# A change to a kernel

A Trainium2 kernel in raw Bass. Each change is traced through the code before it is run; then its result is given, and at the end why.

## The inputs

From the reference program:

~~~python
D_MODEL = 1024
BATCH = 1
SEQ = 256
DEPTH = 1
D_MIX = D_MODEL
HEAD_DIM = 64
D_RWKV = D_MIX // 2
D_NSA = D_MIX - D_RWKV
RWKV_HEADS = D_RWKV // HEAD_DIM
NSA_Q_HEADS = D_NSA // HEAD_DIM
NSA_KV_HEADS = 2
NSA_GROUP = NSA_Q_HEADS // NSA_KV_HEADS
D_KV = NSA_KV_HEADS * HEAD_DIM
LORA_W = 64
LORA_A = 64
LORA_G = 128
RWKV_SIZES = (D_RWKV, D_RWKV, D_RWKV, LORA_W, LORA_A, LORA_G)
N_RWKV_COLS = sum(RWKV_SIZES)
CMP_BLOCK = 32
CMP_STRIDE = 16
CMP_HIDDEN = 256
SEL_BLOCK = 64
SEL_TOPK = 16
WINDOW = 512
Q_BLOCK = 128
NSA_SIZES = (D_NSA, D_KV, D_KV, D_KV, D_KV, D_KV, D_KV, 3 * NSA_Q_HEADS)
N_NSA_COLS = sum(NSA_SIZES)
N_IN = N_RWKV_COLS + N_NSA_COLS
D_FF = -(-8 * D_MODEL // (3 * 256)) * 256
NORM_EPS = 1e-6
GN_EPS = 64e-5
NEG = -1e30
BIG = 1e30
DEPTH_2 = 2
EPS = 1e-6
BLOCK_Q = 128
D_FF_2 = 2816
GLA_HEADS = 4
GLA_DK = 64
GLA_DV = 128
GLA_GATE_RANK = 16
GLA_GATE_NORMALIZER = 16.0
GLA_CHUNK = 64
FOX_HEADS = 8
FOX_DH = 64
DSA_HEADS = 16
DSA_DH = 64
def setup_inputs(seed=0):
    out = dict(first_inputs(seed))
    for name, value in second_inputs(seed + 1).items():
        if name != "x":
            out[name + "_2"] = value
    return out
def setup_inputs(seed=0):
    import zlib
    import numpy as np
    out = dict(_drawn_inputs(seed))
    spreads = {}
    factors = {'rwkv_k_k': 2.725,
     'rwkv_lnx_w': 2.933,
     'rwkv_lnx_b': 4.095,
     'nsa_pe_k': 5.528,
     'gla_b_gate_2': 5.475,
     'gla_norm_g_2': 3.893,
     'mla_kv_norm_g_2': 8.0,
     'final_norm_g_2': 2.73}
    for name, (base, spread) in spreads.items():
        noise = np.random.default_rng([zlib.crc32(name.encode()), seed]).standard_normal(out[name].shape)
        drawn = base * np.exp(spread * noise) if base else spread * noise
        out[name] = __import__('jax').numpy.asarray(drawn.astype(out[name].dtype))
    for name, factor in factors.items():
        out[name] = (out[name] * factor).astype(out[name].dtype)
    return out
~~~

## The kernel

This version passes the check below. Parts that the changes do not touch are left out, as marked.

~~~python
from contextlib import ExitStack
import numpy as np
import concourse.bass as bass
from concourse import mybir
F32 = mybir.dt.float32
F32R = mybir.dt.float32r
U8 = mybir.dt.uint8
ALU = mybir.AluOpType
ACT = mybir.ActivationFunctionType
AX = mybir.AxisListType
P = 128
T, D = 256, 1024
# ... lines 13 to 15 left out
HD = 64
# ... lines 17 to 19 left out
LEVELS = 7
# ... lines 21 to 30 left out
CONSTS = [("ident", P), ("neg_half", 2 * 16), ("gain_c", 10 * KC),
          ("mu", 14), ("w0", 4), ("a0", 4), ("k_k", 4), ("k_a", 4), ("r_k", 4), ("lnx_w", 4), ("lnx_b", 4),
          ("gla_b", 2), ("gla_norm", 1), ("fox_b", 1), ("kv_norm", 2), ("q_scale", 4),
          ("reverse", P), ("pair_ones", P), ("ones", P), ("w2", 512), ("a2", 512), ("g2", 512), ("gate_w", KC * 24),
# ... lines 35 to 42 left out
MASKS = 512 + 2 * LEVELS * P
IN_ITEMS = ([("col", 0), ("col", 1)] + [("col", b) for b in range(2, 6)] + [("zw", j) for j in range(4)]
            + [("za", j) for j in range(4)] + [("g", j) for j in range(4)] + [("col", b) for b in range(6, 22)]
            + [("tok", 0), ("tok", 1), ("gate", 0)])
EVEN_ITEMS = ([("small", 0)] + [("col", b) for b in range(4)] + [("gz", 0), ("gz", 1)]
              + [("tok", t, n) for n in range(3) for t in range(TT)] + [("col", b) for b in range(12, 24)])
GLA_AFTER = {("col", 12): 0, ("col", 13): 1, ("col", 14): 2}
# ... lines 50 to 61 left out
def build(nc, x_in, wstream, gains, consts_in, masks_in, scratch, out):
    ctx = ExitStack()
    with ctx:
        at = {}
        def sb(name, shape, dt=F32):
            at[name] = nc.sbuf_base
            return ctx.enter_context(nc.sbuf_tensor(name, shape, dt))
        def over(name, shape, under, skip=0):
            return nc.alloc_sbuf_tensor_at(name, shape, F32R, offset=at[under] + 4 * skip)
        names = ("x0_loaded x1_loaded first_loaded consts_loaded masks_loaded masks_ready gain0 gain1 land0 land1 "
# ... lines 72 to 78 stand in the diff
                 "gates_ready gates_ps gate_tok S_ps max_ready p_ready pT_ps npT_ev pT_ev0 pT_ev1 o_ps o_ready oT_ps gk_ab gk_cs "
                 "gla_k go_ready f_ps gla_ready c_ss c_rs c_n c_ps c_ev w_ps w_ev dbias_ready idx_ps idx_relu idx_acc sel_ready t5_ps t5_sb t5_out "
                 "t5_in stored").split()
        s = {n: ctx.enter_context(nc.semaphore(n)) for n in names}
        x = sb("x", [P, TT, D])
# ... lines 84 to 92 left out
        msk = sb("msk", [P, MASKS], U8)
        small = sb("small", [P, 256])
        WK = 20480
        wk = sb("wk", [P, WK])
        ps = [ctx.enter_context(nc.psum_tensor(f"ps{i}", [P, 512], F32)) for i in range(8)]
        def C(name, lo=0, hi=None):
            o, n = COL[name]
            return cst[:, o + lo:o + (n if hi is None else hi)]
        def W(off, *shape):
            n = int(np.prod(shape))
            a = wk[:, off:off + n]
            if len(shape) == 2:
                a = a.rearrange("p (a b) -> p a b", b=shape[1])
            if len(shape) == 3:
                a = a.rearrange("p (a b c) -> p a b c", b=shape[1], c=shape[2])
            return a
# ... lines 109 to 132 left out
        pr, pk, pv = W(0, 4, T), W(1024, 4, T), W(2048, 4, T)
        gg, kk, kp = W(3072, 4, T), W(4096, 4, T), W(1024, 4, T)
        sgm, agm = xn[:, 0, :].rearrange("p (a b) -> p a b", b=T), xn[:, 1, :].rearrange("p (a b) -> p a b", b=T)
        ytok = W(5120, TT, 512)
        tmp = W(5120, 4, T)
# ... lines 138 to 143 left out
        raw = W(14336, 4, 257)
        Pb = W(16384, 2, 512)
        csp = W(16384, 4, T)
        lora = W(17408, 2, T)
# ... lines 148 to 152 left out
        vtok = [W(17920, 512), W(5632, 512)]
        A_PAIRS = {("tok", 0): 0, ("tok", 1): 1, ("gate", 0): 2}
        A_COMPRESS = {1: 3, 7: 4, 13: 5, 19: 6, 25: 7}
        bktok = yT[:, 4:8, :].rearrange("p (w c) n -> p w (c n)", w=2)
# ... lines 157 to 162 stand in the diff
        hid = sb("hid", [P, 2, 2, 48])
        kcT = sb("kcT", [P, 2, 16])
        vc = sb("vc", [16, 2, HD])
        gtok = sb("gtok", [P, TT, 24])
# ... lines 167 to 180 left out
        def att_units(kind):
            units = []
            for t in range(TT):
                K, tk = P * (t + 1), slice(t * P, (t + 1) * P)
                if kind == "nsa":
                    for b in range(3):
                        for h in range(8):
                            g, slope = h // 4, 2.0 ** -(h + 1)
                            u = dict(q=qT[:, h % 4, tk], scale=slope)
# ... lines 190 to 197 left out
                if kind == "fox":
                    for h in range(8):
                        units.insert(2 * h + t, dict(
                            q=fqT[:, h // 2, tk], k=fkT[h // 4][:, h // 2 % 2, h % 2, 0:K], K=K, scale=1.0,
                            v=[evtok[:, kt, 512 + h * HD:512 + (h + 1) * HD] for kt in range(t + 1)],
                            dist=fbias[t][:, h, :]))
                if kind == "dsa":
                    for h in range(16):
                        units.append(dict(q=oqT[:, h // 2, tk], k=khT[h % 2][:, h // 2, 0:K], K=K, scale=1.0,
# ... lines 207 to 245 left out
        USED = {"in": [{"col": [it[1]], "tok": [22, 23] if it[1] else []}.get(it[0], []) for it in IN_ITEMS],
                "even": [[] for _ in EVEN_ITEMS], "odd": [[] for _ in ODD_ITEMS]}
        LOOK = {"in": 3, "even": 6, "odd": 6}
        for n, it in enumerate(EVEN_ITEMS):
            if it[0] == "col":
# ... lines 251 to 253 left out
        for n, it in enumerate(ODD_ITEMS):
# ... lines 255 to 266 left out
        for k, items in (("in", IN_ITEMS), ("even", EVEN_ITEMS), ("odd", ODD_ITEMS)):
            for n in range(len(items)):
                late = n - {"in": len(items), "even": EVEN_ITEMS.index(("col", 12)), "odd": ODD_ITEMS.index(("q", 4))}[k]
# ... lines 270 to 272 left out
        def fox_steps(it):
            if it[0] == "col" and it[1] >= FOX_FROM:
# ... lines 275 to 277 left out
        PIECES = [[(0, 1, 3, 0), (1, 1, 6, 5), None], [("heads", 4, 7, 7), ("heads", 6, 8, 7), None],
# ... lines 279 to 297 left out
        @block.sync
        def _(sp):
            for t in range(TT):
                sp.dma_start(x[:, t, :], x_in[t * P:(t + 1) * P, :]).then_inc(s[f"x{t}_loaded"], 16)
            for i in range(RING):
# ... lines 303 to 309 stand in the diff
                    sp.wait_ge(s[f"free{j}"], r + 1)
                    sp.dma_start(ring[:, j, :],
                                 wstream[bass.ds(r * RING + (RING + j), 1)].rearrange("a p n -> p (a n)")
                                 ).then_inc(s[f"land{j}"], 16)
            for i in range(RING * (rounds + 1), NSLOTS):
                sp.wait_ge(s[f"free{i % RING}"], i // RING)
                sp.dma_start(ring[:, i % RING, :], wstream[i]).then_inc(s[f"land{i % RING}"], 16)
            for t in range(TT):
                for half in range(2):
                    sp.wait_ge(s[("out0_ready", "out1_ready")[t]], half + 1)
                    sp.dma_start(out[t * P:(t + 1) * P, half * 512:(half + 1) * 512],
                                 x[:, t, half * 512:(half + 1) * 512]).then_inc(s["stored"], 16)
            sp.wait_ge(s["stored"], 16 * 2 * TT)
# ... lines 323 to 325 left out
        def _(pe):
            def land(i):
                pe.wait_ge(s[f"land{i % RING}"], 16 * (i // RING + 1))
            def mm(o, l, r, start=True, stop=True):
                return pe.matmul(o, l, r, start=start, stop=stop, skip_group_check=True)
# ... lines 331 to 438 left out
            def piece(o, j):
# ... lines 440 to 442 left out
                if o == 1:
                    if j == 0:
                        pe.wait_ge(s["item_ev"], IB["even"] + EVEN_ITEMS.index(("col", 11 + 1)))
# ... lines 446 to 452 left out
                if o == 2:
                    pe.wait_ge(s["item_ev"], IB["odd"] + len(ODD_ITEMS))
# ... lines 455 to 511 left out
            def item(q):
                if BANK_BEFORE[q]:
                    pe.wait_ge(s["item_ev"], BANK_BEFORE[q])
# ... lines 515 to 540 left out
            def freed(n, i):
                pe.wait_ge(s["item_ps"], n)
                pe.sem_inc(s[f"free{i % RING}"], 1)
            def w_in():
                b = BASE["w_in"]
                for n, it in enumerate(IN_ITEMS):
                    q = IB["in"] + n
                    bank = item(q)
                    if it[0] == "col":
                        last = col_split("in", bank, it[1], None if n else 0)
                    elif it[0] in ("zw", "za", "g"):
                        if it == ("zw", 0):
                            pe.wait_ge(s["consts_loaded"], 16)
                            pe.wait_ge(s["lora_in"], 3)
# ... lines 555 to 560 left out
                        for k in range(KC):
                            for m, (a, p) in enumerate(PASSES):
                                last = mm(bank[0:24, 0:T], w_gate[a][:, 24 * k:24 * k + 24], uT_r[p][:, k, :],
                                          k == 0 and m == 0, k == KC - 1 and m == 2)
                    last.then_inc(s["item_ps"], 1)
# ... lines 566 to 575 stand in the diff
                            last = mm(ps[2 + c // 2][:, (c % 2) * T:(c % 2 + 1) * T], C("pair_ones"), tmp[:, c, :])
                        last.then_inc(s["bon_ps"], 1)
                    if it == ("col", 16):
                        pe.wait_ge(s["shift_ready"], 14)
                        for t in range(TT):
                            rwkv_tok(ps[t], pv, t)
# ... lines 582 to 587 left out
            def rwkv_A(p):
                t, c, k = p // 4, p % 4, p // 2
                tk = slice(t * P, (t + 1) * P)
# ... lines 591 to 596 left out
                rows_ = [slice(HD * h, HD * (h + 1)) for h in range(2)]
# ... lines 598 to 729 left out
            def gla_T(t):
                pe.wait_ge(s["yn_ready"], 2 + t + 1)
                pe.wait_ge(s["item_ev"], IB["even"] + len(EVEN_ITEMS) - 2 + t)
# ... lines 733 to 735 left out
            def compress():
                b = BASE["cmp_w1"]
                pe.wait_ge(s["cmp_z"], 2)
                pe.wait_ge(s["item_ev"], IB["in"] + len(IN_ITEMS))
# ... lines 740 to 776 left out
            def fox(i):
                units, b = UN["fox"], UB["fox"]
                n = len(units)
                if i < n:
                    u, a = b + i, units[i]
                    pe.wait_ge(s["item_ev"], IB["even"] + EVEN_ITEMS.index(("col", 13 + 2 * (i // 4))) + 1)
# ... lines 783 to 805 left out
            def dsa(i):
                units, b = UN["dsa"], UB["dsa"]
                n = len(units)
                if i < n:
                    u, a = b + i, units[i]
                    if i < 16:
                        pe.wait_ge(s["item_ev"], IB["odd"] + ODD_ITEMS.index(("kh", i // 2)) + 1)
# ... lines 813 to 833 left out
            def even_in():
                b = BASE["even_in"]
                for n, it in enumerate(EVEN_ITEMS):
# ... lines 837 to 844 left out
                    elif it[0] == "gz":
                        if it[1] == 0:
                            pe.wait_ge(s["item_ev"], IB["even"] + 1)
# ... lines 848 to 854 left out
                    last.then_inc(s["item_ps"], 1)
# ... lines 856 to 887 left out
            def gla(stage):
# ... lines 889 to 894 left out
                if stage == 1:
                    pe.wait_ge(s["item_ev"], IB["even"] + EVEN_ITEMS.index(("col", 12)))
# ... lines 897 to 905 left out
            def odd_in():
                b = BASE["odd_in"]
                b_ukv = BASE["uk_uv"]
                def idx(m):
# ... lines 910 to 912 left out
                    if m == 0:
                        pe.wait_ge(s["item_ev"], IB["odd"] + ODD_ITEMS.index(("qi", 3)) + 1)
                    mm(ps[m % 2][:, 0:P * (t + 1)], qiT[:, h // 2, t * P:(t + 1) * P],
                       kiT[:, h % 2, 0:P * (t + 1)]).then_inc(s["idx_ps"], 1)
                for n, it in enumerate(ODD_ITEMS):
# ... lines 918 to 954 left out
                    last.then_inc(s["item_ps"], 1)
# ... lines 956 to 961 left out
                    if it == ("qi", 0):
                        pe.wait_ge(s["item_ev"], IB["odd"] + ODD_ITEMS.index(("small", 0)) + 1)
# ... lines 964 to 1002 left out
        def _(act):
            cnt = {}
            def A(ins, name="a_step", n=1):
                cnt[name] = cnt.get(name, 0) + n
                ins.then_inc(s[name], n)
                act.wait_ge(s[name], cnt[name])
# ... lines 1009 to 1019 left out
            def split_hi(n, t):
                for c in range(KC):
                    if c % 4 == 0 or t and c % 2 == 0:
                        act.wait_ge(s["xT_ps"], 6 * TN[n] + (2 + c // 2 if t else c // 4) + 1)
                    act.mul(uT_r[0][:, c, t * P:(t + 1) * P], xT_at(n, t, c), gain_c(n, c)).then_inc(s["uT_hi"], 1)
# ... lines 1025 to 1066 left out
            def ffn(f, norm):
# ... lines 1068 to 1093 left out
                step(0)
                step(1)
                with act.Fori(0, 4 * LOOPS, 4) as r:
                    for j in range(4):
                        step(2 + j, r, r * 4)
# ... lines 1099 to 1104 stand in the diff
                    bank = ps[ITEM_BANK[q]][:, 0:T]
                    name, j = it
# ... lines 1107 to 1113 stand in the diff
                        if j == 1:
                            act.wait_ge(s["shift_ready"], 2)
                            A(act.activation(td[0:64, :], lora[0:64, 0, :], ACT.Tanh), "lora_in")
                            A(act.copy(td[64:128, :], lora[64:128, 0, :]), "lora_in")
# ... lines 1118 to 1125 stand in the diff
                        A(act.mul(qT[:, j - 14, :], bank, C("q_scale", j - 14, j - 13)), "item_ev")
                    elif name == "col" and j in (18, 19):
                        z = (zk, zv)[j - 18]
                        for g in range(2):
                            for par in range(2):
                                ins = act.copy(z[par * HD:(par + 1) * HD, g, :], bank[g * HD:(g + 1) * HD, par:T:2])
                                A(ins, "item_ev" if (g, par) == (1, 1) else "a_step")
                        act.copy(z[:, 2, 0:16], C(("pe_k", "pe_v")[j - 18])).then_inc(s["cmp_z"], 1)
                    elif name == "col" and j in (20, 21):
                        for g in range(2):
                            r = slice(g * HD, (g + 1) * HD)
                            A(act.copy((ksT, kwT)[j - 20][r, g, :], bank[r, :]), "item_ev" if g else "a_step")
                    elif name == "tok":
                        A(act.copy(vsw[:, j, :], bank), "item_ev")
                    else:
# ... lines 1141 to 1147 stand in the diff
                            act.wait_ge(s["tok_ps"], t + 1)
                            A(act.copy(vtok[t], ps[t][:, :]), "tok_ev")
                    if name == "col" and 14 <= j < 18:
                        if j == 14:
                            act.wait_ge(s["csm_ready"], 1)
# ... lines 1153 to 1156 left out
            def decays(c):
                for t in range(TT):
                    tk = slice(t * P, (t + 1) * P)
                    i = 2 * c + t
                    for o, src, sc, b0 in ((E1, cs, -DECAY, 32), (E2, cs, DECAY, 40), (E3, csp, -DECAY, 32)):
                        act.activation(o[:, c, tk], src[:, c, tk], ACT.Exp, scale=sc,
                                       bias=small[:, b0 + i:b0 + i + 1]).then_inc(s["e_ready"], 1)
                if c == 3:
                    act.activation(small[:, 48:52], small[:, 52:56], ACT.Exp, scale=-DECAY).then_inc(s["e_ready"], 1)
# ... lines 1166 to 1205 left out
            def nsa(i):
                units = UN["nsa"]
                n = len(units)
                if 1 <= i < n + 1:
# ... lines 1210 to 1215 left out
                    act.activation(nPp[:, u % 3, 0:a["K"]], nSS[:, u % 3, 0:a["K"]], ACT.Exp, scale=-1.0,
                                   bias=nmax[:, u % 4:u % 4 + 1],
# ... lines 1218 to 1279 left out
            def fox(i):
                units, b = UN["fox"], UB["fox"]
                n = len(units)
                if 1 <= i < n + 1:
# ... lines 1284 to 1287 left out
                    act.activation(fPp[:, u % 3, 0:a["K"]], fSS[:, u % 3, 0:a["K"]], ACT.Exp, scale=-1.0,
                                   bias=nmax[:, u % 4:u % 4 + 1],
# ... lines 1290 to 1296 left out
            def dsa(i):
                units, b = UN["dsa"], UB["dsa"]
                n = len(units)
                if 1 <= i < n + 1:
# ... lines 1301 to 1306 left out
                    act.activation(fPp[:, u % 3, 0:a["K"]], fSS[:, u % 3, 0:a["K"]], ACT.Exp, scale=-1.0,
                                   bias=nmax[:, u % 4:u % 4 + 1],
# ... lines 1309 to 1315 left out
            def even_in():
                for n, it in enumerate(EVEN_ITEMS):
# ... lines 1318 to 1321 left out
                    act.wait_ge(s["item_ps"], q + 1)
# ... lines 1323 to 1372 left out
            def gla_decays():
                act.wait_ge(s["gk_cs"], 1)
                for c in range(2):
                    for t in range(TT):
                        tk = slice(t * P, (t + 1) * P)
                        i = 2 * c + t
                        act.activation(gE1[:, c, tk], gcs[:, c, tk], ACT.Exp, scale=1 / 16.0,
                                       bias=small[:, 64 + i:65 + i]).then_inc(s["e_ready"], 1)
                        act.activation(gE2[:, c, tk], gcs[:, c, tk], ACT.Exp, scale=-1 / 16.0,
                                       bias=small[:, 72 + i:73 + i]).then_inc(s["e_ready"], 1)
                act.activation(small[:, 80:82], small[:, 84:86], ACT.Exp, scale=1 / 16.0).then_inc(s["e_ready"], 1)
# ... lines 1384 to 1390 left out
            def odd_in():
                for n, it in enumerate(ODD_ITEMS):
# ... lines 1393 to 1406 left out
                    act.wait_ge(s["item_ps"], q + 1)
# ... lines 1408 to 1436 left out
                    if it == ("qi", 3):
                        act.wait_ge(s["c_ps"], 1)
                        for c in range(2):
                            A(act.mul(cT[:, c, :], ps[3][:, c * T:(c + 1) * T], C("kv_norm", c, c + 1)),
# ... lines 1441 to 1476 left out
            for half in range(2):
                hs = slice(half * 512, (half + 1) * 512)
                act.wait_ge(s["rstd_ready"], 2 * 9 + 2)
                act.wait_ge(s["xg_ready"], half + 1)
                act.mul(x[:, 1, hs], xn[:, 1, hs], rstd(9)[:, 1:2]).then_inc(s["out1_ready"], 1)
        @block.gpsimd
        def _(gp):
            cnt = {}
            def G(ins, name="g_step"):
                cnt[name] = cnt.get(name, 0) + 1
                ins.then_inc(s[name], 1)
                gp.wait_ge(s[name], cnt[name])
            def rsqrt(o, i, scale, eps, name):
                n = i.shape[1]
                G(gp.tensor_scalar(o, i, scale, eps, ALU.mult, ALU.add))
                G(gp.tensor_tensor(o, o, C("neg_half", 0, n), ALU.pow), name)
            def norm(n):
                o = rstd(n)
                gp.wait_ge(s["ss_ready"], SQ0[n] + 1)
                rsqrt(o[:, 0:1], ss[0], 1.0, 1e-6, "rstd_ready")
                gp.wait_ge(s["ss_ready"], SQ0[n] + 2)
                if SQ_PARTS[n] == 2:
                    rsqrt(o[:, 1:2], ss[1], 1.0, 1e-6, "rstd_ready")
                else:
                    G(gp.tensor_scalar(small[:, 9:10], ss[1], 1.0, 1e-6, ALU.mult, ALU.add))
                    gp.wait_ge(s["ss_ready"], SQ0[n] + 3)
                    G(gp.tensor_tensor(o[:, 1:2], ss[2], small[:, 9:10], ALU.add))
                    G(gp.tensor_tensor(o[:, 1:2], o[:, 1:2], C("neg_half", 0, 1), ALU.pow), "rstd_ready")
            G(gp.memset(raw[:, :, 0:1], 0.0), "scan_in")
# ... lines 1506 to 1511 stand in the diff
            for k in (ksT, kwT, kcT[:]):
                G(gp.memset(k, 0.0), "pads_ready")
            G(gp.memset(Sst, 0.0))
            gp.wait_ge(s["shift_ready"], 14)
            eye = ident.unsqueeze(1).to_broadcast([P, 4, P])
            for k in range(QUADS):
                G(gp.tensor_copy(Mm[:, 4 * k:4 * k + 4, :], eye), "eye_ready")
            gp.wait_ge(s["ab_ready"], 1)
            for k in range(QUADS):
                G(gp.tensor_copy(Mt[:, 4 * k:4 * k + 4, :], eye), "eye_ready")
                if k == 3:
                    gp.wait_ge(s["item_ps"], IB["in"] + len(IN_ITEMS))
                G(gp.memset(AA4[k], 0.0), "id_ready")
            for t in range(TT):
                gp.wait_ge(s["var_ready"], t + 1)
# ... lines 1527 to 1531 left out
            for k in fkT:
                G(gp.memset(k, 0.0), "pads_ready")
            G(gp.memset(gA, 0.0), "id_ready")
            G(gp.memset(gS, 0.0), "id_ready")
            for t in range(TT):
                gp.wait_ge(s["var_ready"], 2 + t + 1)
# ... lines 1538 to 1541 left out
            G(gp.memset(kiT, 0.0), "pads_ready")
            G(gp.memset(khT[0], 0.0), "pads_ready")
            gp.wait_ge(s["xT_ps"], 6 * TN[7] + 6)
            G(gp.memset(khT[1], 0.0), "pads_ready")
            gp.wait_ge(s["c_ss"], 2)
            rsqrt(small[:, 90:92], small[:, 88:90], 1.0 / 256, 1e-6, "c_rs")
            gp.wait_ge(s["t5_in"], 16)
            for i, a in enumerate(UN["dsa"]):
                u, K = UB["dsa"] + i, a["K"]
                gp.wait_ge(s["sel_ready"], i // 16 + 1)
                if i >= 4:
                    gp.wait_ge(s["max_ready"], u - 3)
                G(gp.tensor_tensor(dbias[:, i % 4, 0:K], a["t5"], a["sel"], ALU.add), "dbias_ready")
# ... lines 1555 to 1557 left out
        def _(v):
            cnt = {}
            def V(ins, name="v_step"):
                cnt[name] = cnt.get(name, 0) + 1
                ins.then_inc(s[name], 1)
                v.wait_ge(s[name], cnt[name])
# ... lines 1564 to 1567 left out
            def split_lo(n):
                for t in range(TT):
                    for c in range(KC):
                        step = 2 if t else 4
                        v.wait_ge(s["uT_hi"], 16 * TN[n] + KC * t + c // step * step + step)
                        tk = slice(t * P, (t + 1) * P)
                        v.scalar_tensor_tensor(uT_r[1][:, c, tk], xT_at(n, t, c), gain_c(n, c),
                                               uT_r[0][:, c, tk].bitcast(F32), ALU.mult, ALU.subtract
# ... lines 1576 to 1602 left out
            def lo_block(kind, blk):
                i = (BASE[kind_slot(kind)] + blk // 3) % RING
                v.wait_ge(s["hi_blk"], PB[kind] + blk + 1)
                f = blk % 3 * P
                view = lambda r: r[:, i, :].rearrange("p (k f) -> p k f", k=KC)[:, :, f:f + P]
                v.tensor_tensor(view(ring_r), view(ring), w_h[kind][blk // 3 % 2][:, :, f:f + P].bitcast(F32),
                                ALU.subtract).then_inc(s["lo_blk"], 1)
            def lo_a(f, c, r=0):
                q, i = FC * f, BASE[f"ffn{f}"] + c
                v.wait_ge(s["hi_a"], r + (q + c + 1))
                v.tensor_tensor(w_gu[:, c % 2, 1, :], slot(i)[:, 0:2 * D], w_gu[:, c % 2, 0, :].bitcast(F32),
                                ALU.subtract).then_inc(s["lo_a"], 1)
            def lo_b(f, c, r=0):
                q, i = FC * f, BASE[f"ffn{f}"] + c
                v.wait_ge(s["hi_b"], r + (q + c + 1))
                v.tensor_tensor(w_dn[:, c % 2, 1, :], slot(i)[:, 2 * D:3 * D], w_dn[:, c % 2, 0, :].bitcast(F32),
                                ALU.subtract).then_inc(s["lo_b"], 1)
                v.wait_ge(s["lo_b"], r + (q + c + 1))
                v.sem_inc(s[f"free{i % RING}"], 1)
            def residual(scale, n, last, value):
                for i, (t, half) in enumerate(PARTS):
# ... lines 1624 to 1628 left out
                    V(v.scalar_tensor_tensor(xs, ps[2 * t + half][:, :], scale, xs, ALU.mult, ALU.add), "x_done")
            def ffn(f, scale):
                q = FC * f
                def step(c, r=0):
# ... lines 1633 to 1646 left out
                    v.tensor_tensor(hr[:, 1, :], h, hr[:, 0, :].bitcast(F32), ALU.subtract).then_inc(s["h_ready"], 1)
# ... lines 1648 to 1651 left out
                    elif f == 1 and c == FC - 2:
                        lo_block("even", 0)
                        v.wait_ge(s["small_hi"], 1)
                        v.tensor_tensor(w_small[1][:, :], C("even_small"), w_small[0][:, :].bitcast(F32),
                                        ALU.subtract).then_inc(s["small_lo"], 1)
                    elif f == 3 and c == FC - 1:
                        lo_block("odd", 0)
                        v.wait_ge(s["small_hi"], 2)
                        v.tensor_tensor(w_osmall[1][:, :], C("odd_small"), w_osmall[0][:, :].bitcast(F32),
                                        ALU.subtract).then_inc(s["small_lo"], 1)
# ... lines 1662 to 1669 left out
                        step(2 + j, r)
                for c in range(2 + 4 * LOOPS, FC):
                    step(c)
                residual(scale, NORM_AFTER_FFN[f], "down_done", q + FC)
# ... lines 1674 to 1685 stand in the diff
                            v.wait_ge(s["gate_hi"], 1)
                            v.tensor_tensor(w_gate[1][:, :], C("gate_w"), w_gate[0][:, :].bitcast(F32),
                                            ALU.subtract).then_inc(s["gate_lo"], 1)
                lo_block("in", 1)
                lo_block("in", 2)
# ... lines 1691 to 1718 stand in the diff
                    V(v.scalar_tensor_tensor(tmp[:, c, :], pr[:, c, :], C("r_k", c, c + 1), kp[:, c, :],
                                             ALU.mult, ALU.mult), "rk_ready" if c == 3 else "v_step")
                shift([10])
                lo_block("in", 14)
                shift([11])
                lo_block("in", 15)
                for c in range(4):
                    for t in range(TT):
                        tk = slice(t * P, (t + 1) * P)
                        V(v.tensor_tensor_scan(cs[:, c, tk], C("ones"), sgm[:, c, tk], 0.0, ALU.mult, ALU.add))
                V(v.tensor_tensor(csp, cs, sgm, ALU.subtract))
# ... lines 1730 to 1732 left out
                V(v.tensor_tensor(small[:, 52:56], cs[:, :, 127], cs[:, :, 63], ALU.subtract))
                V(v.tensor_tensor(small[:, 52:56], small[:, 52:56], cs[:, :, 191], ALU.add), "csm_ready")
                for j in range(12, 14):
                    shift([j])
                    lo_block("in", j + 4)
                lo_block("in", 18)
                v.wait_ge(s["bon_ps"], 1)
                v.wait_ge(s["tok_ps"], 2)
                for c in range(2):
                    V(v.tensor_tensor(pv[:, 2 * c:2 * c + 2, :], ps[2 + c][:, :].rearrange("p (a b) -> p a b", a=2),
                                      pv[:, 2 * c:2 * c + 2, :], ALU.mult), "bonus_read" if c else "v_step")
                lo_block("in", 19)
                arv = arT.rearrange("p c t (w n) -> p c t w n", w=2)
                for c in range(4):
                    v.wait_ge(s["e_ready"], 6 * c + 6)
                    re = lambda a: a[:, c, :].rearrange("p (t n) -> p t n", t=2)
                    V(v.scalar_tensor_tensor(arv[:, c, :, 0, :], re(kk), -1.0, re(E3), ALU.mult, ALU.mult))
                    V(v.tensor_tensor(arv[:, c, :, 1, :], re(pr), re(E1), ALU.mult))
                    if c % 2:
                        lo_block("in", 20 + c // 2)
                V(v.tensor_tensor(bT, kk, agm, ALU.mult))
                V(v.tensor_tensor(bT, bT, E2, ALU.mult))
                lo_block("in", 22)
                v.wait_ge(s["e_ready"], 25)
                V(v.tensor_tensor(kT_, kp, E2, ALU.mult), "ab_ready")
                lo_block("in", 23)
            def rwkv():
                for u in range(RWKV_UNITS):
# ... lines 1761 to 1767 left out
                    if u % 4 == 3:
                        v.wait_ge(s["Mm_ps"], 4 * (k + 1))
                        for par in range(2):
                            V(v.copy_predicated(Mm[:, 4 * k + par:4 * k + 4:2, :],
                                                mask(0).unsqueeze(1).to_broadcast([P, 2, P]),
                                                ps[2 + par][:, 0:256].rearrange("p (u n) -> p u n", u=2)),
                              "M_ready" if par else "v_step")
                i = 0
                for q in range((LEVELS - 1) * QUADS):
# ... lines 1777 to 1781 left out
                    lv, qs = q // QUADS + 1, slice(4 * (q % QUADS), 4 * (q % QUADS) + 4)
# ... lines 1783 to 1830 left out
            def nsa_result(g):
# ... lines 1832 to 1836 left out
                dst = onsa[:, t, :].rearrange("p (h n) -> p h n", h=8)
# ... lines 1838 to 1920 left out
            def piece(o, j):
                v.wait_ge(s["y_hi"], Y0[o] + j + 1)
                if PIECES[o][j] is None:
                    ins = v.tensor_tensor(uT_r[1][:, 0:4, :], yT[:, 0:4, :], uT_r[0][:, 0:4, :].bitcast(F32),
                                          ALU.subtract)
                else:
# ... lines 1927 to 1930 left out
                    ins = v.tensor_tensor(uT_r[1][at_], ps[bank][:, :].rearrange("p (c n) -> p c n", c=n),
                                          uT_r[0][at_].bitcast(F32), ALU.subtract)
                ins.then_inc(s["y_lo"], 1)
            def w_lo(o, b, c):
                v.wait_ge(s["wo_hi"], KC * o + c + 1)
                i, f = (b + c // 3) % RING, c % 3 * D
                v.tensor_tensor(ring_r[:, i, f:f + D], ring[:, i, f:f + D], wo_h[o][:, f:f + D].bitcast(F32),
                                ALU.subtract).then_inc(s["wo_lo"], 1)
# ... lines 1939 to 1955 left out
            def even_in():
                for blk in range(1, 10):
                    lo_block("even", blk)
                v.wait_ge(s["item_ev"], IB["even"] + EVEN_ITEMS.index(("gz", 1)) + 1)
# ... lines 1960 to 2143 left out
    return list(np.concatenate([g, u, down.reshape(FC, P, D)], axis=2))
# ... lines 2145 to 2150 left out
def lay_out(i):
# ... lines 2152 to 2157 left out
    in_cols = np.concatenate([rwkv, q, kv + r(256), kv + 256 + r(128), kv + 512 + r(128), kv + 384 + r(128),
                              kv + 640 + r(128)])
    slots = column_blocks(w_in, in_cols)
    pieces = np.concatenate([i["nsa_cmp_k_w1"][0], i["nsa_cmp_v_w1"][0]]).reshape(32, P, 256)
    for a in range(0, 32, 12):
        slots.append(padded(pieces[a:a + 12].transpose(1, 0, 2).reshape(P, -1)))
    slots += row_blocks(np.concatenate([i["w_out"][0][512:], i["w_out"][0][:512]]))
# ... lines 2165 to 2169 left out
    e_cols = np.concatenate([r(0, 512), 512 + r(512), 2576 + r(512)]
                            + [a + P * j + r(P) for j in range(4) for a in (1552, 2064)] + [1024 + r(512)])
    slots += column_blocks(ev, e_cols)
    slots += row_blocks(np.concatenate([i["even_w_out_2"][0][512:], i["even_w_out_2"][0][:512]]))
    slots += ffn2(0, 1) + ffn2(1, 0)
    o_cols = np.concatenate([1792 + r(64), 1792 + r(64), 1024 + r(256), 1280 + r(512), r(1024)])
# ... lines 2176 to 2185 left out
    gain_c = np.concatenate([columns(g) for g in gains], axis=1)
    gains = np.concatenate([gains[2], gains[9]])
# ... lines 2188 to 2190 left out
    z64 = np.zeros((64, 512), np.float32)
    ck2 = i["nsa_cmp_k_w2"][0].reshape(2, P, HD).transpose(1, 0, 2)
    cv2 = i["nsa_cmp_v_w2"][0].reshape(2, P, HD).transpose(1, 0, 2).reshape(P, P)
    p_, c_ = np.arange(P)[:, None], np.arange(T)[None, :]
    dist = P + p_ - c_
    causal = np.where(dist >= 0, 0.0, NEG)
    end = np.arange(16)[None, :] * CMP_STRIDE + 31
    cmp_d = np.concatenate([np.where(end <= t * P + p_, -np.abs(t * P + p_ - end).astype(np.float64), NEG)
                            for t in range(TT)], axis=1)
    d = np.maximum(255 - np.arange(384), 0)
    large = 16 + (np.log(np.maximum(d, 1) / 16) / np.log(8.0) * 16 + 1e-9).astype(np.int64)
    bucket = np.where(d < 16, d, np.minimum(large, 31))
    c = {
        "ident": np.eye(P), "gain_c": gain_c, "reverse": np.eye(P)[::-1], "pair_ones": np.kron(np.eye(2), np.ones((HD, HD))), "ones": np.ones((P, P)),
        "w2": np.concatenate([i["rwkv_w2"][0], z64]), "a2": np.concatenate([z64, i["rwkv_a2"][0]]),
        "g2": i["rwkv_g2"][0], "gate_w": small_w(w_in, q0 + 1280 + r(24)),
        "even_small": small_w(np.concatenate([ev, np.zeros((D, 1), ev.dtype)], axis=1),
                              np.concatenate([1536 + r(16), np.full(16, -1), 3088 + r(8)])), "odd_small": small_w(od, 1856 + r(8)),
        "gla_gate": rows(i["gla_w_gate_2"][0]), "ck2": np.concatenate([ck2, ck2], axis=2).reshape(P, 256), "cv2": cv2,
        "pe_k": i["nsa_pe_k"][0].reshape(16, P).T, "pe_v": i["nsa_pe_v"][0].reshape(16, P).T,
        "t5": rows(i["t5_table_2"]), "t5_onehot": rows((bucket[None, :] == np.arange(32)[:, None]).astype(np.float32)),
        "alibi": np.where(dist >= 0, -dist, NEG), "alibi_cmp": cmp_d,
        "any_ok": np.concatenate([(p_ + t * P >= 31).astype(np.float32) for t in range(TT)], axis=1),
        "causal": causal, "causal_r": causal[::-1], "neg_half": np.full((P, 32), -0.5),
        "mu": columns(i["mu_shift"][0][rwkv]), "w0": columns(i["rwkv_w0"][0]), "a0": columns(i["rwkv_a0"][0]),
        "k_k": columns(i["rwkv_k_k"][0]), "k_a": columns(i["rwkv_k_a"][0]), "r_k": columns(i["rwkv_r_k"][0].reshape(-1)),
        "lnx_w": columns(i["rwkv_lnx_w"][0]), "lnx_b": columns(i["rwkv_lnx_b"][0]), "gla_b": columns(i["gla_b_gate_2"][0]),
        "gla_norm": columns(i["gla_norm_g_2"][0]), "fox_b": rows(i["fox_b_f_2"][0][:, None]),
        "q_scale": HD ** -0.5 * 2.0 ** (1 + np.arange(4)[None, :] + 4 * (p_ // HD)),
        "kv_norm": columns(i["mla_kv_norm_g_2"][0]),
    }
    for name, n in CONSTS:
        assert c[name].shape == (P, n), (name, c[name].shape)
# ... lines 2224 to 2230 stand in the diff
    import concourse.bacc as bacc
    from concourse.bass_utils import run_bass_kernel_spmd
    arrays = lay_out({k: np.asarray(v) for k, v in inputs.items()})
    nc = bacc.Bacc("TRN2", target_bir_lowering=False, num_devices=1)
# ... lines 2235 to 2240 left out
~~~

## The check

Each version is built for the chip and then run in the instruction-level simulator with its race detector on. The run must end, and the outputs must be finite and agree with the reference within bounds. A version can fail by a data race, a semaphore race, a deadlock, NaN or inf, wrong values, a read of memory that it has not written, or a refusal by the build. The simulator fills memory that was never written with NaN and refuses most reads of bytes that still belong to an earlier tile. The race detector takes semaphore waits and drains, with what follows from them, as order. Queue order serves between TensorE's matmuls and transposes, except in the row-tile case below; on another engine it does not order a compute instruction's write after an earlier compute instruction's read, whatever the distance. It also counts as data races, when nothing orders them, two engines on one PSUM bank and 32-partition quadrant, reads included; two matmuls from different row tiles of one tiling mode into one bank and quadrant; and two Pool instructions in which different Q7 cores both read or both write the same 16 partitions, the cores being counted from each operand's start partition. A wait on an engine's compute instruction covers its earlier compute instructions. Most reads of SBUF or PSUM bytes last written under another tensor's name are refused, padding included.

## Change 1, to the kernel above

~~~diff
--- before.py
+++ after.py
@@ -72,7 +72,7 @@
                  "land2 land3 free0 free1 free2 free3 a_step v_step g_step ss_ready rstd_ready diag_ready x_done "
                  "g23_ready xg_ready x2_done out0_ready out1_ready xT_ps acc_done bc_ps bc_ready gu_gate gu_ps gs_ready us_ready silu_ready h_mul h_hi h_ready down_done hi_a hi_b lo_a lo_b hi_blk lo_blk "
                  "small_hi small_lo gate_hi gate_lo uT_hi uT_lo rwkv_ready y_hi y_lo wo_hi wo_lo op_chunk "
-                 "item_ps item_ev shift_ready lora_in raw_free kk_sq n2_ps kk_clamped kk_sqrt rk_ready bon_ps "
+                 "item_ps item_ev shift_ready lora_in rest_ready raw_in raw_free kk_sq a_scaled n2_ps kk_clamped kk_sqrt kk_inv inv_ps kk_ready rk_ready bon_ps "
                  "bonus_read pads_ready eye_ready csm_ready e_ready scan_in ab_ready tok_ps tok_ev id_ready A_ps Mm_ps "
                  "A_read P_ps P_ev dM_ps M_ready MT_ps Mt_ready rhs_ps rhs_ev sa_ps sa_ev y_ps s_ps y_ev s_ev var_ready "
                  "grs_ready yn_ready ynT_ps ynT_ev cmp_z cmp_h cmp_row cmp_hT cmp_hact cmp_kv cmp_ready "
@@ -157,6 +157,10 @@
         Sst = ffb[:, 0:2, :].rearrange("p a (c n) -> p (a c) n", c=2)
         RH, SA = ffb[:, 2:4, :].rearrange("p a n -> p (a n)"), Pb[:, 0, :]
         glT = ffb[:, 3, :]
+        shifted = [lora[:, 0, :], lora[:, 1, :]] + [m[:, j, :] for m in (pk, pr, pv) for j in range(4)]
+        a_scale = W(8192, 4, T)
+        mu_rest, k_a_rest = small[:, 224:238], small[:, 238:242]
+        spread_heads = W(10240 + MASKS, P)
         misc = sb("misc", [P, 1280])
         zk, zv = (misc[:, 384 * i:384 * (i + 1)].rearrange("p (a n) -> p a n", a=3) for i in range(2))
         vsw = misc[:, 768:1280].rearrange("p (t n) -> p t n", t=TT)
@@ -303,7 +307,7 @@
                 sp.dma_start(ring[:, i, :], wstream[i]).then_inc(s[f"land{i}"], 16)
                 if i == 1:
                     sp.dma_start(cst[:, FIRST:NCONST], consts_in[:, FIRST:NCONST]).then_inc(s["consts_loaded"], 16)
-            sp.dma_start(W(10240, MASKS), masks_in).then_inc(s["masks_loaded"], 16)
+            sp.dma_start(W(10240, MASKS + P), masks_in).then_inc(s["masks_loaded"], 16)
             rounds = (NSLOTS - RING) // RING
             with sp.Fori(0, rounds) as r:
                 for j in range(RING):
@@ -566,10 +570,16 @@
                     if (it[0] == "col" and it[1] % 3 == 2) or it == ("tok", 1):
                         freed(q + 1, b + 7 if it[0] == "tok" else b + it[1] // 3)
                     if it == ("g", 3):
-                        pe.wait_ge(s["kk_sq"], 1)
+                        pe.wait_ge(s["kk_sq"], 4)
                         for c in range(4):
-                            last = mm(ps[c // 2][:, (c % 2) * T:(c % 2 + 1) * T], C("pair_ones"), tmp[:, c, :])
+                            last = mm(ps[0][32 * c:32 * c + 32, 0:T], C("pair_ones")[:, 0:P:4], tmp[:, c, :])
                         last.then_inc(s["n2_ps"], 1)
+                    if it == ("col", 8):
+                        pe.wait_ge(s["kk_inv"], 1)
+                        pe.wait_ge(s["masks_loaded"], 16)
+                        for c in range(4):
+                            r = slice(32 * c, 32 * c + 32)
+                            mm(ps[c][:, 0:T], spread_heads[r, :], tmp[r, 0, :]).then_inc(s["inv_ps"], 1)
                     if it == ("col", 14):
                         pe.wait_ge(s["rk_ready"], 1)
                         for c in range(4):
@@ -1099,6 +1109,7 @@
                 for c in range(2 + 4 * LOOPS, FC):
                     step(c)
             def w_in():
+                act.wait_ge(s["rest_ready"], 2)
                 for n, it in enumerate(IN_ITEMS):
                     q = IB["in"] + n
                     act.wait_ge(s["item_ps"], q + 1)
@@ -1107,7 +1118,8 @@
                     if name == "col" and j < 14:
                         if j >= 4:
                             act.wait_ge(s["raw_free"], j - 3)
-                        A(act.copy(raw[:, j % 4, 1:257], bank), "item_ev")
+                        act.copy(raw[:, j % 4, 1:257], bank).then_inc(s["raw_in"], 1)
+                        A(act.mul(shifted[j], bank, mu_rest[:, j:j + 1]), "item_ev")
                         if j == 5:
                             act.wait_ge(s["consts_loaded"], 16)
                             act.copy(w_gate[0][:, :], C("gate_w")).then_inc(s["gate_hi"], 1)
@@ -1118,8 +1130,15 @@
                             A(act.activation(tg, lora[:, 1, :], ACT.Sigmoid), "lora_in")
                     elif name == "zw":
                         A(act.activation(sgm[:, j, :], bank, ACT.Sigmoid, bias=C("w0", j, j + 1)), "item_ev")
+                        if j == 3:
+                            act.wait_ge(s["shift_ready"], 6)
+                            for c in range(4):
+                                act.activation(tmp[:, c, :], pk[:, c, :], ACT.Square, scale=C("k_k", c, c + 1)
+                                               ).then_inc(s["kk_sq"], 1)
                     elif name == "za":
                         A(act.activation(agm[:, j, :], bank, ACT.Sigmoid, bias=C("a0", j, j + 1)), "item_ev")
+                        act.activation(a_scale[:, j, :], agm[:, j, :], ACT.Identity, scale=C("k_a", j, j + 1),
+                                       bias=k_a_rest[:, j:j + 1]).then_inc(s["a_scaled"], 1)
                     elif name == "g":
                         A(act.copy(gg[:, j, :], bank), "item_ev")
                     elif name == "col" and j < 18:
@@ -1141,7 +1160,7 @@
                         A(act.copy(glT[0:24, :], bank[0:24, :]), "item_ev")
                     if it == ("col", 7):
                         act.wait_ge(s["kk_clamped"], 1)
-                        A(act.activation(tmp, tmp, ACT.Sqrt), "kk_sqrt")
+                        A(act.activation(tmp[:, 0, :], tmp[:, 0, :], ACT.Sqrt), "kk_sqrt")
                     hi_after("in", n)
                     if it == ("col", 17):
                         for t in range(TT):
@@ -1506,6 +1525,8 @@
             G(gp.memset(zk[:, 2, :], 0.0), "scan_in")
             G(gp.memset(zv[:, 2, :], 0.0), "scan_in")
             gp.wait_ge(s["first_loaded"], 16)
+            G(gp.tensor_scalar(mu_rest, C("mu"), -1.0, 1.0, ALU.mult, ALU.add), "rest_ready")
+            G(gp.tensor_scalar(k_a_rest, C("k_a"), -1.0, 1.0, ALU.mult, ALU.add), "rest_ready")
             norm(0)
             gp.wait_ge(s["masks_loaded"], 16)
             G(gp.tensor_copy(msk[:], W(10240, MASKS)), "masks_ready")
@@ -1674,12 +1695,11 @@
             def w_in():
                 v.wait_ge(s["scan_in"], 3)
                 order = {j: n for n, it in enumerate(IN_ITEMS) if it[0] == "col" for j in [it[1]]}
-                dst = [lora[:, 0, :], lora[:, 1, :]] + [m[:, j, :] for m in (pk, pr, pv) for j in range(4)]
                 def shift(js):
                     for j in js:
+                        v.wait_ge(s["raw_in"], j + 1)
                         v.wait_ge(s["item_ev"], IB["in"] + order[j] + 1)
-                        V(v.tensor_tensor(dst[j], raw[:, j % 4, 0:256], raw[:, j % 4, 1:257], ALU.subtract))
-                        V(v.scalar_tensor_tensor(dst[j], dst[j], C("mu", j, j + 1), raw[:, j % 4, 1:257],
+                        V(v.scalar_tensor_tensor(shifted[j], raw[:, j % 4, 0:256], C("mu", j, j + 1), shifted[j],
                                                  ALU.mult, ALU.add), "shift_ready")
                         v.sem_inc(s["raw_free"], 1)
                         if j == 10:
@@ -1691,28 +1711,23 @@
                 for j in range(6):
                     shift([j])
                     lo_block("in", j + 3)
-                for c in range(4):
-                    V(v.tensor_scalar(kk[:, c, :], pk[:, c, :], C("k_k", c, c + 1), None, ALU.mult))
-                V(v.tensor_tensor(tmp, kk, kk, ALU.mult), "kk_sq")
                 lo_block("in", 9)
                 v.wait_ge(s["n2_ps"], 1)
-                for c in range(2):
-                    V(v.tensor_scalar(tmp[:, 2 * c:2 * c + 2, :], ps[c][:, :].rearrange("p (a b) -> p a b", a=2),
-                                      1e-24, None, ALU.max), "kk_clamped" if c else "v_step")
+                V(v.tensor_scalar(tmp[:, 0, :], ps[0][:, 0:T], 1e-24, None, ALU.max), "kk_clamped")
                 shift([6])
                 lo_block("in", 10)
                 shift([7])
+                lo_block("in", 11)
                 v.wait_ge(s["kk_sqrt"], 1)
-                for c in range(4):
-                    V(v.reciprocal(tmp[:, c, :], tmp[:, c, :]))
-                    if c == 1:
-                        lo_block("in", 11)
-                V(v.tensor_tensor(kk, kk, tmp, ALU.mult))
+                V(v.reciprocal(tmp[:, 0, :], tmp[:, 0, :]), "kk_inv")
                 shift([8])
                 lo_block("in", 12)
                 for c in range(4):
-                    V(v.tensor_scalar(tmp[:, c, :], agm[:, c, :], -1.0, C("k_a", c, c + 1), ALU.add, ALU.mult))
-                V(v.scalar_tensor_tensor(kp, tmp, 1.0, pk, ALU.add, ALU.mult))
+                    v.wait_ge(s["inv_ps"], c + 1)
+                    V(v.scalar_tensor_tensor(kk[:, c, :], pk[:, c, :], C("k_k", c, c + 1),
+                                             ps[c][:, 0:T], ALU.mult, ALU.mult), "kk_ready")
+                v.wait_ge(s["a_scaled"], 4)
+                V(v.tensor_tensor(kp, a_scale, pk, ALU.mult))
                 shift([9])
                 lo_block("in", 13)
                 for c in range(4):
@@ -2224,7 +2239,8 @@
     consts = np.concatenate([c[name].astype(np.float32) for name, _ in CONSTS], axis=1)
     strict, incl = (p_ < p_.T), (p_ <= p_.T)
     below = [((p_ // b) % 2 == 1) & (p_.T // b == p_ // b - 1) for b in (1 << lv for lv in range(LEVELS))]
-    masks = np.concatenate([strict, incl, strict, incl] + below + [m.T for m in below], axis=1).astype(np.float32)
+    heads = np.where(p_ % 32 // 16 == p_.T // HD, 1 / 16, 0.0)
+    masks = np.concatenate([strict, incl, strict, incl] + below + [m.T for m in below] + [heads], axis=1).astype(np.float32)
     return {"x_in": np.ascontiguousarray(i["x"][0]), "wstream": wstream, "gains": gains, "consts_in": consts,
             "masks_in": masks}
 def kernel(**inputs):
~~~

### Trace

1. Hunks in order.
 - Names: adds `rest_ready raw_in a_scaled kk_inv inv_ps kk_ready`.
 - Views: `shifted` (old `dst`), `a_scale` = wk 8192..9216, `mu_rest`/`k_a_rest` = small 224..242, `spread_heads` = wk 12544..12672 (MASKS = 512+1792 = 2304).
 - SP: the mask DMA widens to 2432 columns, wk 10240..12672.
 - PE: four M=32 matmuls into ps[0] quadrants; four K=32 matmuls into ps[0]..ps[3] after ("col", 8).
 - ACT: `rest_ready` wait, raw copy plus scaled copy, squares at ("zw", 3), `a_scale`, sqrt on tmp[:, 0, :] only.
 - Pool: two `tensor_scalar` into small.
 - Vector: one-instruction shift, clamp/reciprocal on 256 columns, kk from PSUM, kp from `a_scale`.
 - Host: a `heads` block appended to the masks.

2. Shift arithmetic. ACT writes `shifted[j]` = cur*(1-mu). Vector then does `raw[:, j % 4, 0:256]`*mu + `shifted[j]`, equal to the former (prev-cur)*mu+cur. Columns 0..255 of raw are the previous token, column 0 zeroed under `scan_in`. In and out are the same addresses element by element.

3. Shift order. The raw copy increments `raw_in`, and the mul goes through `A(..., "item_ev")`, which waits. Vector waits for `raw_in` j+1 and `item_ev`. For j=0: 1 and IB+1; j=6 (n=18): 7 and IB+19; j=13: 14. The `raw_free` wait j-3 guards reuse of raw[:, j%4]: for j=4, one increment, after `V` waited for shift 0. PE's bank reuse waits on `item_ev`, from the mul, later on ACT than the copy; a wait covers earlier instructions, so both bank reads are covered. For `shifted[j]` itself, PE's `item_ps` precedes ACT's write, as it does for the raw write.

4. `mu_rest`. Pool writes it after `first_loaded`, each `G` waits, and ACT waits `rest_ready` 2 at the head of w_in. Is mu inside the first load? The old shift([0]) read `C("mu")` with no printed wait on `consts_loaded`. FIRST is not printed, and whether k_a lies below it cannot be read here. Visible small columns are 9..10, 32..56, 64..92; the place of `rstd` is left out.

5. Squares: could ("zw", 3) wait for ever on `shift_ready` 6? Vector reaches shift([5]) after `lo_block` 3..7. `lo_block("in", 7)` needs the eighth hi block. `hi_after` is left out. If the lookahead of 3 counted items, block 7 (n=19) would come at n=16, after zw 3 at n=9, and this would lock. But `USED` gives ("tok", 0) nothing and ("tok", 1) blocks 22 and 23, so it lists blocks an item finishes with; col b then triggers block b+3. Vector's own `lo_block("in", j + 3)` after shift j matches that. Block 7 therefore comes after col 4, n=4, before zw. So the printed lines support no lock there.

6. Square data. shifted[2..5] are pk[0..3], so `shift_ready` 6 means pk is complete. `C("k_k")` follows ACT's `rest_ready` wait at the head of w_in, which comes behind Pool's `first_loaded` wait. Four increments meet PE's `wait_ge(s["kk_sq"], 4)`. tmp has not been written earlier within this phase.

7. n2 matmuls. lhsT `C("pair_ones")[:, 0:P:4]` takes columns 0,4,..,124: sixteen for head 0, sixteen for head 1. Output partitions 32c..32c+31 of ps[0], K=128. All share one row tile; column tiles may share a bank at different partitions, and start=True clears only the quadrant written. `n2_ps` on the last covers all four, since matmuls finish in program order (the Trainium skill, TensorE page). Vector clamps ps[0][:, 0:T] into tmp[:, 0, :]; PE's reads of tmp are done by `n2_ps`, and ACT's writes by `kk_sq` through PE.

8. Chain: clamp -> `kk_clamped` -> ACT sqrt at col 7 -> `kk_sqrt` -> reciprocal -> `kk_inv` -> PE. Is there a cycle? Before the reciprocal Vector runs `lo_block("in", 11)`, needing the hi of block 11, issued by ACT after col 8 (n=20). PE's wait on `kk_inv` sits after `last.then_inc(s["item_ps"], 1)` for col 8, so ACT can take n=20: `raw_free` 5 is met, and hi 11 follows. Vector then goes on. It closes with no item to spare. Both close.

9. Spread matmuls. lhsT `spread_heads[r, :]` is [32,128], rhs tmp[r, 0, :] is [32,256]; start partitions 0/32/64/96 match row tiles. Outputs go to ps[0], ps[1], ps[2], ps[3]: different row tiles in different banks, so the row-tile collision does not arise. Values: row p has 1/16 where p%32//16 equals column//64, sixteen equal values times 1/16, giving head 2c or 2c+1 correctly.

10. Does the queue-order exception for row tiles spoil `inv_ps`? Vector waits c+1 while the four increments come from four row tiles. If their completions were unordered, `inv_ps` 1 could come from tile 3. The TensorE page states that matmuls are strict FIFO in start and end, different row groups included, and its single increment on the last tile rests on that. The count is therefore ordered on the chip; the detector's exception is a residual risk.

11. ps[0] was read by the clamp before `kk_inv`, so the rewrite is ordered. ps[1..3] last served the norm transposes, whose readers had fed uT by the end of col 0. ITEM_BANK is left out; the old code put bonus results in ps[2..3] and token results in ps[0..1] among running items, which points to items lying elsewhere. Later writes: `bon_ps` waits `rk_ready`, after Vector's kk reads; token matmuls wait `shift_ready` 14.

12. spread_heads bytes. They come by the mask DMA under the name wk, PE waits `masks_loaded`, and they must survive to col 8. Printed views pr, pk, pv, gg, kk, tmp, a_scale, raw, lora miss 12544..12672. The left-out lines 138 to 143 hold others (cs, E1..E3, arT); cs is scanned after shift 11 and E1..E3 follow `csm_ready`, both after `inv_ps` 4. The place of td and tg, written earlier, cannot be seen.

13. kk and kp. `scalar_tensor_tensor` has one SBUF and one PSUM tensor, legal on Vector. kk reads pk before kp overwrites the same bytes, and ACT's Square reads are ordered by `kk_sq` -> `n2_ps`. `a_scale` = a*k_a + 1 - k_a, so kp = pk*(1+(a-1)*k_a) as before; `a_scaled` 4 is waited. Later rk writes to tmp follow `inv_ps` 4, so PE's tmp reads are finished.

14. Host: `heads` broadcasts to [128,128], total 2432 columns, matching the DMA; `msk` still copies 2304.

15. Weighing: no printed line yields a fault. The riskiest new access is PE's read of `spread_heads` with its row-tiled increments; `pe.wait_ge(s["masks_loaded"], 16)` and the separate banks `ps[c]` close it. The tight lock at col 8 is closed by `item_ps` being raised first. The forecast is a pass, with doubt left for unseen layout and the row-tile count.

Verdict before the run: it passes the check (chance of passing: 72 in 100).

### Result

The version passed the check. It also gave the right result on a Trainium2 chip.

## Why change 1 passed

A near version failed with a data race:

~~~text
PsumBankConflict: PSUM bank conflict (core 0): PE WRITE(ps0) and the earlier PE WRITE(ps0) both use PSUM bank 0, partitions 0-31, and nothing orders them: the earlier instruction is PE instruction #249 and engine PE is only synchronized with PE instructions through #248. PSUM collision: two Tensor Engine matmuls from different row tiles (stationary operands at SBUF partitions 0 and 32, tiling mode 32x128) write the same PSUM bank quadrant (partitions 0-127 and 0-127) without ordering. The PE array runs different row tiles of one tiling mode concurrently; on trn2 this is NRT error 1004 (PSUM_COLLISION) at 4 or more fp32 columns per matmul and silently wrong sums at 1-2 columns.
[cut]
~~~

From that version to this one:

~~~diff
--- before.py
+++ after.py
@@ -73,5 +73,5 @@
                  "g23_ready xg_ready x2_done out0_ready out1_ready xT_ps acc_done bc_ps bc_ready gu_gate gu_ps gs_ready us_ready silu_ready h_mul h_hi h_ready down_done hi_a hi_b lo_a lo_b hi_blk lo_blk "
                  "small_hi small_lo gate_hi gate_lo uT_hi uT_lo rwkv_ready y_hi y_lo wo_hi wo_lo op_chunk "
-                 "item_ps item_ev shift_ready lora_in rest_ready raw_in raw_free kk_sq a_scaled n2_ps kk_clamped kk_sqrt kk_inv inv_ps rk_ready bon_ps "
+                 "item_ps item_ev shift_ready lora_in rest_ready raw_in raw_free kk_sq a_scaled n2_ps kk_clamped kk_sqrt kk_inv inv_ps kk_ready rk_ready bon_ps "
                  "bonus_read pads_ready eye_ready csm_ready e_ready scan_in ab_ready tok_ps tok_ev id_ready A_ps Mm_ps "
                  "A_read P_ps P_ev dM_ps M_ready MT_ps Mt_ready rhs_ps rhs_ev sa_ps sa_ev y_ps s_ps y_ev s_ev var_ready "
@@ -580,6 +580,5 @@
                         for c in range(4):
                             r = slice(32 * c, 32 * c + 32)
-                            last = mm(ps[c // 2][:, (c % 2) * T:(c % 2 + 1) * T], spread_heads[r, :], tmp[r, 0, :])
-                        last.then_inc(s["inv_ps"], 1)
+                            mm(ps[c][:, 0:T], spread_heads[r, :], tmp[r, 0, :]).then_inc(s["inv_ps"], 1)
                     if it == ("col", 14):
                         pe.wait_ge(s["rk_ready"], 1)
@@ -1724,8 +1723,8 @@
                 shift([8])
                 lo_block("in", 12)
-                v.wait_ge(s["inv_ps"], 1)
                 for c in range(4):
+                    v.wait_ge(s["inv_ps"], c + 1)
                     V(v.scalar_tensor_tensor(kk[:, c, :], pk[:, c, :], C("k_k", c, c + 1),
-                                             ps[c // 2][:, (c % 2) * T:(c % 2 + 1) * T], ALU.mult, ALU.mult))
+                                             ps[c][:, 0:T], ALU.mult, ALU.mult), "kk_ready")
                 v.wait_ge(s["a_scaled"], 4)
                 V(v.tensor_tensor(kp, a_scale, pk, ALU.mult))
~~~

The easiest place to break is the set of spread matmuls after ("col", 8). Each takes `spread_heads[r, :]` and `tmp[r, 0, :]` with `r = slice(32 * c, 32 * c + 32)`, so the four sit in four row tiles, and each writes all 128 output partitions. Different row tiles of one tiling mode may not write one PSUM bank and quadrant unordered; the message and the PSUM skill page both state this.

The passing version writes `ps[c][:, 0:T]`, one bank per row tile. The near version wrote `ps[c // 2][:, (c % 2) * T:(c % 2 + 1) * T]`, which put c=0 and c=1 both into ps0. The message names exactly that: stationary operands at SBUF partitions 0 and 32, tiling mode 32x128, both in bank 0. Disjoint columns did not help, because the rule goes by bank and quadrant. Its single `inv_ps` on the last matmul became one increment per matmul, with `v.wait_ge(s["inv_ps"], c + 1)` before each read; whether that part alone was needed was not run.

The earlier norm matmuls share ps[0] safely: `ps[0][32 * c:32 * c + 32, 0:T]` has K=128, one row tile, and separate quadrants.

The trace in hindsight. The forecast was right. Step 9 decided it: four row tiles, four banks ps[0] to ps[3], the very point on which the near version failed. Step 8's near-lock at col 8 is sound: `item_ps` is raised before PE waits for `kk_inv`, so ACT can pass n=20 and release block 11. Step 5 rested on inferring `hi_after` from `USED`, step 4 on an unseen FIRST, step 11 on an unseen `ITEM_BANK`, and step 12 on unseen views; the pass settles these for the simulator's schedule, and the correct chip run agrees. Step 10's doubt about `inv_ps` counted across row tiles is settled for the detector: it accepted the four increments.

To carry over. When a matmul is cut into K=32 slices at different start partitions and nothing orders them, check that no two row tiles write the same PSUM bank and quadrant, since disjoint columns there still collide.
